# A change to a kernel

A Trainium2 kernel in Tile. Each change is traced through the code before it is run; then its result is given, and at the end why.

## The inputs

From the reference program:

~~~python
D_MODEL = 2048
BATCH = 1
SEQ = 256
DEPTH = 1
HEAD_DIM = 64
N_HEADS_TOTAL = D_MODEL // HEAD_DIM
N_HEADS_A = N_HEADS_TOTAL // 4
N_KV_A = N_HEADS_A // 4
N_HEADS_B = N_HEADS_TOTAL // 4
N_HEADS_C = N_HEADS_TOTAL // 2
BLOCK = 128
WINDOW_A = 128
DILATED_PAIRS = ((128, 1), (512, 4), (2048, 16))
N_BUCKETS = 32
T5_MAX_DIST = 2048
D_FF = 256 * (-(-(8 * D_MODEL // 3) // 256))
CONV_WIDTH = 3
EPS = 1e-6
NEG_INF = -1e30
A_Q = N_HEADS_A * HEAD_DIM
A_KV = N_KV_A * HEAD_DIM
B_W = N_HEADS_B * HEAD_DIM
C_W = N_HEADS_C * HEAD_DIM
IN_WIDTH = A_Q + 2 * A_KV + 3 * B_W + 3 * C_W
MIX_WIDTH = A_Q + B_W + C_W
DEPTH_2 = 2
GRID_W = 64
CTX_LEN = 256
N_MIXERS = 2
N_POOL_LAYERS = (DEPTH_2 + N_MIXERS - 1) // N_MIXERS
N_MLA_LAYERS = DEPTH_2 // N_MIXERS
POOL_WIDTH = D_MODEL
POOL_GROUPS = 4
POOL_GROUP_DIM = POOL_WIDTH // POOL_GROUPS
POOL_WINDOWS = (2, 4, 8, 16)
MLA_HEADS = 16
Q_LORA_RANK = 512
KV_LORA_RANK = 512
QK_NOPE_DIM = 128
QK_ROPE_DIM = 64
V_HEAD_DIM = 128
def setup_inputs(seed=0):
    out = dict(first_inputs(seed))
    for name, value in second_inputs(seed + 1).items():
        if name != "x":
            out[name + "_2"] = value
    return out
def setup_inputs(seed=0):
    import zlib
    import numpy as np
    out = dict(_drawn_inputs(seed))
    spreads = {}
    factors = {'a_q_gain': 6.169,
     'a_k_gain': 7.846,
     'a_sinks': 40.955,
     'c_q_gain': 4.794,
     'c_k_gain': 5.183,
     'mix_out_gain': 3.412,
     'ffn_norm': 4.783,
     'conv_b': 4.823,
     'ada_b_2': 35.284,
     'pool_b_grp_2': 64.0,
     'mla_q_norm_2': 34.713,
     'ctx_2': 2.82,
     'pre_norm_2': 5.004,
     'post_norm_2': 8.0,
     'pool_scale_2': 8.0,
     'mla_kv_norm_2': 8.0}
    for name, (base, spread) in spreads.items():
        noise = np.random.default_rng([zlib.crc32(name.encode()), seed]).standard_normal(out[name].shape)
        drawn = base * np.exp(spread * noise) if base else spread * noise
        out[name] = __import__('jax').numpy.asarray(drawn.astype(out[name].dtype))
    for name, factor in factors.items():
        out[name] = (out[name] * factor).astype(out[name].dtype)
    return out
~~~

## The kernel

This version passes the check below. Parts that the changes do not touch are left out, as marked.

~~~python
import math
from collections import deque
from contextlib import ExitStack
import numpy as np
import concourse.bass as bass
import concourse.tile as tile
from concourse import mybir
from concourse._compat import with_exitstack
F32 = mybir.dt.float32
F32R = mybir.dt.float32r
AF = mybir.ActivationFunctionType
ALU = mybir.AluOpType
AX = mybir.AxisListType
PSUM = bass.MemoryType.PSUM
P = 128
S = 256
D = 2048
# ... lines 18 to 27 left out
ROPE_BASE = 10000.0
MLA_H = 16
LORA = 512
MLA_SCALE = (128 + 64) ** -0.5
POOL_WINDOWS = (2, 4, 8, 16)
FFN_SEGS = (12, 10, 12, 10)
WO_K = list(range(8, 16)) + list(range(4, 8)) + list(range(0, 4))
WO_ORDER = [(u, cg) for cg in range(2) for u in range(4)] + [(u, cg) for u in range(4, 8) for cg in range(2)]
_VEC = [
    ("c", 16), ("c_ctx", 16), ("attn_norm", 16), ("aq", 1), ("ak", 1), ("cq", 1), ("ck", 1),
    ("mix", 16), ("ada_b", 96), ("ffn_norm", 16), ("conv_b", 88), ("conv_w", 264),
    ("pre", 32), ("b_grp", 16), ("pool_scale", 16), ("q_norm", 4), ("kv_norm", 4),
    ("post", 32),
]
VOFF, _n = {}, 0
for _name, _rows in _VEC:
    VOFF[_name] = _n
    _n += _rows
NVEC = -(-_n // P) * P
NVT = NVEC // P
NG, AU, AD, AP = (2, 3, -1, (2, 3))
SF, A2, E0, E1, PS, SKP, DBL = (0, 0, 1, 1, 16, (), (20, 24, 28, 38, 42, 46, 56, 60))
class Weights:
    RAW, SPL = 5, 3
    LEAD, SLEAD = 8, 2
    def __init__(self, nc, pool, units):
        self.nc, self.pool, self.units = nc, pool, units
        self.raw, self.hi, self.lo = {}, {}, {}
        self.halves, self.rest = False, None
        self.i = 0
        self.loaded = 0
        self.split = 0
    def _load(self, u):
        key, src, ab, kind = self.units[u]
        t = self.pool.tile([P, 1024], F32, tag="wraw", name=f"wr{u}", bufs=self.RAW)
        n = ab[0] * ab[1]
        self.raw[u] = t
        if len(src.shape) == 4:
            dst = t[:, :n].rearrange("p (a h b) -> p a h b", a=src.shape[1], h=src.shape[2])
            for i in range(src.shape[1]):
                self.nc.sync.dma_start(dst[:, i], src[:, i])
        else:
# ... lines 70 to 130 left out
class Pipe:
    def __init__(self, every=1):
        self.queue, self.active, self.done, self.every = deque(), [], False, every
    def run(self):
        t = 0
        while self.queue or self.active or not self.done:
# ... lines 137 to 142 left out
            if self.queue and t % self.every == 0:
                item = self.queue.popleft()
                self.active.append([item, 1])
# ... lines 146 to 149 left out
class Kernel:
# ... lines 151 to 164 left out
    def name(self, s):
        self.uid += 1
        return f"{s}_{self.uid}"
    def bank(self, b):
        return self.psum.tile([P, 512], F32, tag=f"b{b}", name=self.name(f"b{b}"))
# ... lines 170 to 174 left out
    def transpose(self, out, in_):
        self.nc.tensor.transpose(out, in_, self.ident)
# ... lines 177 to 182 left out
        else:
            e = e[:, : r.shape[1]]
        g.tensor_tensor(r, r, e, op=ALU.pow)
    def later(self, gen):
        self.bg.append(gen)
        if self.lastly in self.bg:
            self.bg.remove(self.lastly)
            self.bg.append(self.lastly)
        return gen
    def steps(self, n=1):
        for _ in range(n):
            for g in list(self.bg):
                try:
                    next(g)
                except StopIteration:
                    self.bg.remove(g)
    def tick(self, n=1):
        while (self.W.peek() or ("",))[0] == "ada":
            self.ada_unit()
        if SF:
            self.steps(n)
        while (self.W.peek() or ("",))[0] == "adv":
            self.ada_unit()
        if not SF:
            self.steps(n)
    def finish(self, *gens):
        while any(g in self.bg for g in gens) if gens else self.bg:
            self.steps()
    def xs(self, bank, xh, xl, wh, wl, first, last):
        mm = self.nc.tensor.matmul
        mm(bank, xh, wh, start=first, stop=False)
        mm(bank, xh, wl, start=False, stop=False)
        mm(bank, xl, wh, start=False, stop=last)
    def to_T(self, src, kts, gain, dst, banks, shift=None, each=2, made=None):
        waiting = []
        for i in range(0, len(kts) + each, each):
            parts = []
            for j, kt in enumerate(kts[i : i + each]):
                pt = self.bank(banks[(i + j) % len(banks)])
                for tt in range(2):
                    self.transpose(pt[:, tt * P : tt * P + P], src(tt)[:, (i + j) * P : (i + j + 1) * P])
                parts.append((pt, kt))
            if waiting:
                self.split_T([p for p, _ in waiting], [k for _, k in waiting], gain, dst, shift)
                if made is not None:
                    made.update(k for _, k in waiting)
            waiting = parts
            yield
    def split_T(self, parts, kts, gain, dst, shift=None):
        nc = self.nc
        ts = []
        for ps, kt in zip(parts, kts):
# ... lines 235 to 239 left out
            ts.append(t)
# ... lines 241 to 253 left out
    def setup(self):
        nc, io = self.nc, self.io
        self.cp = self.pool("const")
        self.psum = self.pool("psum", space=PSUM)
        self.big = self.pool("big")
        self.wp = self.pool("weights")
        cp = self.cp
        self.T = self.big.tile([P, KD, 2, 2, S], F32R, name="T")
        self.cst = cp.tile([P, NCST], F32, name="cst")
        nc.scalar.dma_start(self.cst[:, 0:128], io["cst"][:, 0:128])
        self.wka = self.pool("wka")
        self.x0_st = ExitStack()
        self.x0p = self.pool("x0", self.x0_st)
        fv = self.x0p.tile([P, NVT, P], F32, name="fv")
        fvec = io["fvec"].rearrange("(a p) c -> p a c", p=P)
        nc.scalar.dma_start(fv[:, 0], fvec[:, 0])
        nc.scalar.preload_act_table_set("natural_log_exp_and_others")
        self.ident = self.cst[:, 0:128]
        self.triU = self.cst[:, 128:256]
        self.ones = self.cst[:, 256:384]
        self.maskB = self.cst[:, 384:768]
        self.sel = self.cst[:, 768:770]
        self.nhalf = cp.tile([P, 32], F32, name="nhalf")
        nc.gpsimd.memset(self.nhalf, -0.5)
        self.cT = cp.tile([P, KD, 32], F32, name="cT")
        nc.gpsimd.memset(self.cT, 0.0)
        self.cols = cp.tile([P, NVEC], F32, name="cols")
        self.adaC = cp.tile([P, 2, 48, 2], F32, name="adaC")
        self.ssq = self.wka.tile([P, 2, 4], F32, name="ssq")
        self.junk = self.wka.tile([P, 512], F32, name="junk")
        self.x0 = self.x0p.tile([P, 2, D], F32, name="x0")
        xv = io["x"].rearrange("(t p) d -> p t d", p=P)
        self.W = Weights(nc, self.wp, _units(io))
        for c in range(4):
            sl = slice(c * 512, c * 512 + 512)
            nc.sync.dma_start(self.x0[:, :, sl], xv[:, :, sl])
            self.W.load(c + 1)
        nc.scalar.dma_start(fv[:, 1:], fvec[:, 1:])
        self.nsink = cp.tile([P, 8], F32, name="nsink")
        nc.gpsimd.dma_start(self.nsink, io["a_sinks"].partition_broadcast(P))
        self.tab = self.x0p.tile([33, 24], F32, name="tab")
        self.G = self.x0p.tile([33, 2, 384], F32, name="G")
# ... lines 296 to 298 left out
        nc.gpsimd.dma_start(self.cst[:, 128:], io["cst"][:, 128:])
# ... lines 300 to 305 left out
    def ada_unit(self):
# ... lines 307 to 309 left out
        if key[0] == "adv":
            return self.ada_vector(key, w)
        _, l, cg, q = key
        if q == 0:
            while not self.b7_free:
                self.steps()
# ... lines 316 to 323 left out
    def ada_vector(self, key, w):
        nc = self.nc
        _, l, cg, k = key
        if k == 0:
            while not self.acc_free:
                self.steps()
# ... lines 330 to 342 left out
    def ada_sum(self, l, cg, acc):
        for _ in range(3):
# ... lines 345 to 349 left out
        for v in range(2):
            for j in range(4):
                self.nc.tensor.matmul(
                    ps[32 * j : 32 * j + 32, v * 256 : v * 256 + 256], self.ones[:, 0:32], acc[:, v, j * 256 : j * 256 + 256],
# ... lines 354 to 371 left out
    def ada_bias(self, l, cg, n, t, b=None):
# ... lines 373 to 380 left out
    def ada_cols(self, l, cg, ps):
# ... lines 382 to 395 left out
        nc.vector.tensor_reduce(
            t, pt[:, :256].rearrange("p (b q r) -> p b r q", b=2, q=4)[:, :, 0:2, :], axis=AX.X, op=ALU.add
# ... lines 398 to 413 left out
    def hankel(self, dst, h0, n):
        src = self.scr[h0 : h0 + n, :]
        ap = bass.AP(src.tensor, src.offset, [[1, P], [384, n], [1, 256]])
        self.nc.gpsimd.dma_start(dst, ap)
    def mixing(self):
# ... lines 419 to 434 left out
        def x0_rstd():
# ... lines 436 to 439 left out
            nc.vector.tensor_reduce(r0, ss, axis=AX.X, op=ALU.add)
# ... lines 441 to 445 left out
        def group(key, cols, ku, nku):
            ids = [2 * mmb[0], 2 * mmb[0] + 1]
            mmb[0] ^= 1
            banks = [self.bank(i) for i in ids]
            for u in range(nku):
                while u * ku + ku - 1 not in x_ready:
                    self.steps()
                wh, wl = W.next((key, u))
                for tt in range(2):
                    for i in range(ku):
                        k = u * ku + i
                        self.xs(
                            banks[tt][:, :cols],
                            self.T[:, k, 0, 0, tt * P : tt * P + P], self.T[:, k, 1, 0, tt * P : tt * P + P],
                            wh[:, i, :], wl[:, i, :], k == 0, k == KD - 1,
                        )
                self.tick()
            return ids, banks
        xg = self.later(x0_T())
        self.steps()
        W.split_to(1)
        self.steps()
        W.split_to(2)
        self.steps()
        self.later(self.start)
        rg = self.later(x0_rstd())
        first = group("cq0", 512, 2, 8)
        self.finish(xg, rg)
# ... lines 474 to 482 left out
        gq = ap.tile([P, 2], F32, name="gq")
        nc.vector.tensor_scalar(gq[:, 0:1], self.vec("cq", 0), 0.125, None, op0=ALU.mult)
        nc.vector.tensor_scalar(gq[:, 1:2], self.vec("aq", 0), 0.125, None, op0=ALU.mult)
# ... lines 486 to 496 left out
        def chunk_T(banks, gain, scale, dst):
            qn = self.work("qn", [2, 512], bufs=1)
            ids, bk = banks
            if gain is not None:
                sq = self.work("sq", [2, 512], bufs=1)
                ss = self.work("qss", [2, 8])
                for tt in range(2):
                    nc.scalar.activation(sq[:, tt, :], bk[tt], AF.Square)
                yield
                for tt in range(2):
                    nc.vector.tensor_reduce(ss[:, tt, :], hd(sq[:, tt, :]), axis=AX.X, op=ALU.add)
                head_rstd(ss, 8)
                yield
                yield
                for tt in range(2):
                    nc.vector.tensor_tensor(
                        hd(qn[:, tt, :]), hd(bk[tt]), ss[:, tt, :].unsqueeze(2).to_broadcast([P, 8, HD]), op=ALU.mult
                    )
            else:
                for tt in range(2):
                    nc.scalar.activation(qn[:, tt, :], bk[tt], AF.Copy, scale=r0[:, tt : tt + 1])
            yield
            pts = [self.bank(i) for i in ids]
            for i, pt in enumerate(pts):
                for b in range(2):
                    for tt in range(2):
                        c = (2 * i + b) * P
                        self.transpose(pt[:, b * S + tt * P : b * S + tt * P + P], qn[:, tt, c : c + P])
            yield
            for i, pt in enumerate(pts):
                o = dst[:, 2 * i : 2 * i + 2, :]
                nc.scalar.activation(
                    o, pt.rearrange("p (b t) -> p b t", b=2), AF.Copy, scale=gain if gain is not None else scale
                )
# ... lines 531 to 537 left out
        def soft_items(nheads, kT_of, qT, v_of, H, y_of, y0, sink, after):
            sh = {}
            def item(h):
# ... lines 541 to 544 left out
                def s0():
                    kT = kT_of(h)
                    s = st_["s"] = self.bank(4)
                    mm(s[:, 0:256], qT[r, h // 2, 128:256], kT[r, 0:256], start=True, stop=True)
                    mm(s[:, 256:384], qT[r, h // 2, 0:128], kT[r, 0:128], start=True, stop=True)
# ... lines 550 to 609 left out
        def stick_items(qT, kT, V, y, after):
            sh = {}
            def item(h):
# ... lines 613 to 615 left out
                def s0():
                    s = st_["s"] = self.bank(4)
                    mm(s[:, 0:256], kT[r, p, 0:128], qT[r, p, 0:256], start=True, stop=True)
                    mm(s[:, 256:384], kT[r, p, 128:256], qT[r, p, 128:256], start=True, stop=True)
# ... lines 620 to 631 left out
                def s4():
                    R, na = self.bank(5), st_["na"]
                    st_["R"] = R
                    mm(R[:, 256:384], self.triU, na[:, 256:384], start=True, stop=True)
                    mm(R[:, 0:128], self.triU, na[:, 0:128], start=True, stop=True)
                    mm(R[:, 128:256], self.triU, na[:, 128:256], start=True, stop=False)
                    mm(R[:, 128:256], self.ones, na[:, 256:384], start=False, stop=True)
# ... lines 639 to 662 left out
        def norm_mix(y, w, k0):
# ... lines 664 to 670 left out
            nc.vector.tensor_reduce(r, ss[:, :, : w // 512], axis=AX.X, op=ALU.add)
# ... lines 672 to 677 left out
            for k in range(k0, k0 + n, 2):
# ... lines 679 to 692 left out
                items.append([None] * 4 + [s4, s5])
            pipe.queue.extendleft(reversed(items))
        def qkv(nm):
            return (
                ap.tile([P, 4, S], F32, tag="qT", name=nm + "qT", bufs=2),
# ... lines 698 to 706 left out
        for ch in range(2):
            qT, kT, V = qkv(f"c{ch}")
            g1 = self.later(chunk_T(group("cq1", 512, 2, 8) if ch else first, gq[:, 0:1], None, qT))
            g2 = self.later(chunk_T(group(f"ck{ch}", 512, 2, 8), self.vec("ck", 0), None, kT))
            g3 = self.later(chunk_V(group(f"cv{ch}", 512, 2, 8), V))
            items = soft_items(
                8, lambda h, kT=kT: kT[:, h // 2, :], qT, lambda h, V=V: lambda i: V[:, i, h * HD : (h + 1) * HD],
                H_C[:, 8 * ch : 8 * ch + 8, :], lambda: yC, 512 * ch, None,
                (lambda: self.later(norm_mix(yC, 1024, 8))) if ch else None,
            )
            self.later(queue_after([g1, g2, g3], items))
        qT, kT, V = qkv("b")
        g1 = self.later(chunk_T(group("bq", 512, 2, 8), None, 0.125, qT))
        g2 = self.later(chunk_T(group("bk", 512, 2, 8), None, 1.0, kT))
        g3 = self.later(chunk_V(group("bv", 512, 2, 8), V))
        self.later(queue_after([g1, g2, g3], stick_items(qT, kT, V, yB, lambda: self.later(norm_mix(yB, 512, 4)))))
        qT, kT, V = qkv("a")
        kT = kT[:, 0:2, :]
        V = V[:, :, 0:128]
        ids, bk = group("akv", 256, 4, 4)
        def a_kv():
            ss = self.work("qss", [2, 8])
            sq = self.work("sq", [2, 512], bufs=1)
            kn = self.work("qn", [2, 2, 128], bufs=1)
            for tt in range(2):
                nc.scalar.activation(sq[:, tt, :128], bk[tt][:, :128], AF.Square)
                nc.scalar.activation(V[:, tt, :], bk[tt][:, 128:256], AF.Copy, scale=r0[:, tt : tt + 1])
            yield
            for tt in range(2):
                nc.vector.tensor_reduce(ss[:, tt, :2], hd(sq[:, tt, :128]), axis=AX.X, op=ALU.add)
            head_rstd(ss, 2)
            yield
            for tt in range(2):
                for sw in range(2):
                    src, r = hd(bk[tt][:, :128]), ss[:, tt, :2]
                    if sw:
                        src, r = src[:, ::-1, :], r[:, ::-1]
                    nc.vector.tensor_tensor(
                        hd(kn[:, sw, tt, :]), src, r.unsqueeze(2).to_broadcast([P, 2, HD]), op=ALU.mult
                    )
            yield
            pt = self.bank(ids[0])
            for sw in range(2):
                for tt in range(2):
                    self.transpose(pt[:, sw * S + tt * P : sw * S + tt * P + P], kn[:, sw, tt, :])
            yield
            nc.scalar.activation(kT, pt.rearrange("p (b t) -> p b t", b=2), AF.Copy, scale=self.vec("ak", 0))
        g2 = self.later(a_kv())
        g1 = gq_ = self.later(chunk_T(group("aq", 512, 2, 8), gq[:, 1:2], None, qT))
        ya = []
        def y_a():
            if not ya:
                assert 15 in ready
                ya.append(ap.tile([P, 2, 1024], F32, tag="yC", name="yA"))
            return ya[0]
        items = soft_items(
            8, lambda h: kT[:, 0 if h // 4 == h % 2 else 1, :], qT,
            lambda h: lambda i: V[:, i, (h // 4) * HD : (h // 4 + 1) * HD],
            H_A, y_a, 0, nsink, lambda: self.later(norm_mix(ya[0], 512, 0)),
        )
        self.later(queue_after([g1, g2], items))
        for hf in range(2):
            banks = {}
            for n, (u, cg) in enumerate(WO_ORDER):
                ks = WO_K[2 * u : 2 * u + 2]
                while not set(ks) <= ready:
                    self.steps()
                if hf == 0 and n == 0:
                    self.XR = self.xr_pool.tile([P, 2, D], F32, tag="xr", name="XR")
                    nc.gpsimd.dma_start(self.XR, xv)
                W.halves = hf == 0 and u < 6
                if hf == 0 and u == 6 and cg == 0:
                    pipe.done = True
                    self.finish()
                    st.close()
                if u == 0:
                    if hf == 0:
                        ids = [2 * (mmb[0] ^ cg) + tt for tt in range(2)]
                        if cg:
                            self.finish(gq_)
                    else:
                        ids = [4 + 2 * cg + tt for tt in range(2)]
                    for tt in range(2):
                        banks[cg, tt] = self.bank(ids[tt])
                wh, wl = W.next(("wo", hf, u, cg))
                for tt in range(2):
                    for i, k in enumerate(ks):
                        self.xs(
                            banks[cg, tt],
                            self.T[:, k, 0, 1, tt * P : tt * P + P], self.T[:, k, 1, 1, tt * P : tt * P + P],
                            wh[:, i, :], wl[:, i, :], u == 0 and i == 0, u == 7 and i == 1,
                        )
                        if hf == 0 and u < 6 and (tt, i) in (((0, 0), (1, 0)) if n < 4 else ((0, 0), (0, 1), (1, 0))):
                            self.steps()
                            W.flush()
                self.tick()
            g = self.later(self.residual([(2 * hf + cg, tt, banks[cg, tt]) for cg in range(2) for tt in range(2)], True))
            self.later(self.x1_T(hf, g))
    def residual(self, parts, squares):
        nc = self.nc
        prev = []
        for i in range(0, len(parts) + 2, 2):
# ... lines 809 to 811 left out
            if squares:
                for c, tt, _ in prev:
# ... lines 814 to 817 left out
        while after in self.bg:
# ... lines 819 to 833 left out
    def ffn(self):
# ... lines 835 to 842 left out
        def row_scale():
# ... lines 844 to 847 left out
            nc.vector.tensor_reduce(ss, self.ssq, axis=AX.X, op=ALU.add)
# ... lines 849 to 851 left out
            for tt in range(2):
                d = self.work("ct", [S], bufs=7)
                nc.vector.tensor_scalar(d[:, :P], self.ident, ss[:, tt : tt + 1], None, op0=ALU.mult)
                ds.append(d)
            yield
            ps = self.bank(6)
            for tt, d in enumerate(ds):
                nc.tensor.matmul(ps[:, tt * P : tt * P + P], self.ones, d[:, :P], start=True, stop=True)
# ... lines 860 to 862 left out
        def conv(banks, f, us):
            ts = []
            for b in banks:
                t = self.work("ct", [S], bufs=7)
                nc.scalar.copy(t, b[:, 256:512])
                ts.append(t)
# ... lines 869 to 875 left out
            for i, t in enumerate(ts):
                u = self.work("cu", [S], bufs=10)
                nc.scalar.activation(u, t, AF.Identity, scale=self.vec("conv_w", 176 + f + i), bias=self.vec("conv_b", f + i))
                us.append(u)
# ... lines 880 to 908 left out
        for si, n in enumerate(FFN_SEGS):
# ... lines 910 to 913 left out
            for a in range(0, n, 2):
                keep = []
                for half in range(2):
                    banks = [bank() for i in range(2)]
                    for u in range(4):
                        while 4 * u + 3 not in self.h_ready:
                            self.steps()
                        wh, wl = W.next(("up", f0 + a, half, u))
# ... lines 922 to 933 left out
                    if half == 0:
# ... lines 935 to 937 left out
            for hf in range(2):
                banks = {}
                for u in range(n // 2):
                    self.finish(made[u])
# ... lines 942 to 957 left out
        while any(o is not g for o in self.bg):
            self.steps()
        st.close()
    def ctx_norm(self, st):
# ... lines 962 to 968 left out
        for c in range(5):
            if c < 4:
                nc.sync.dma_start(xc[:, :, cols[c]], ctx[:, :, cols[c]])
                for _ in range(4):
# ... lines 973 to 977 left out
        nc.vector.tensor_reduce(r, ss, axis=AX.X, op=ALU.add)
# ... lines 979 to 985 left out
        while not all((0, i) in self.ada_ready for i in range(16)):
# ... lines 987 to 1005 left out
    def pooling(self):
# ... lines 1007 to 1011 left out
        def products(banks, key, rhs, nk, sl=slice(0, 512), steps=1, ready=None):
            for u in range(nk // 4):
                while ready is not None and 4 * u + 3 not in ready:
                    self.steps()
# ... lines 1016 to 1024 left out
                self.tick(steps)
# ... lines 1026 to 1034 left out
        def lat_norm():
            while self.x2_done in self.bg:
                yield
            nc.vector.tensor_reduce(ss, self.ssq, axis=AX.X, op=ALU.add)
# ... lines 1039 to 1055 left out
        first = [pair() for half in range(2)]
        for half in range(2):
            products(first[half], ("pc", 0, half), h_of, KD, slice(256, 512), 2)
        products(first[0], ("pu", 0, 0), h_of, KD, slice(0, 256), 2, n_ready)
        self.finish(g)
# ... lines 1061 to 1072 left out
        def pool_step(banks, g, pT, i0):
# ... lines 1074 to 1076 left out
            for bank in banks:
# ... lines 1078 to 1080 left out
                us.append(u)
            yield
            for u in us:
# ... lines 1084 to 1091 left out
                nc.vector.tensor_tensor(s[:, :, :left], s[:, :, :left], self.edge(g, 0, left), op=ALU.mult)
                if right:
                    nc.vector.tensor_tensor(s[:, :, S - right : S], s[:, :, S - right : S], self.edge(g, 8, right), op=ALU.mult)
                p = self.work("pp", [2, S], bufs=2)
                nc.vector.scalar_tensor_tensor(p, s[:, :, :S], 1.0 / w, u[:, :, 8 : 8 + S], op0=ALU.mult, op1=ALU.subtract)
                ps.append(p.rearrange("p h t -> p (h t)"))
# ... lines 1098 to 1134 left out
        for g in range(4):
            pT = pp.tile([P, 4, 2, 512], F32R, tag="pT", name=f"pT{g}")
            gens = []
            for half in range(2):
                if g == 0:
                    banks = first[half]
                    if half:
                        products(banks, ("pu", 0, half), h_of, KD, slice(0, 256))
                else:
                    banks = pair()
                    products(banks, ("pu", g, half), h_of, KD)
                gens.append(self.later(pool_step(banks, g, pT, 2 * half)))
            for half in range(2):
                banks = pair()
                products(banks, ("pg", g, half), h_of, KD)
                gens.append(self.later(gate_step(banks, 4 * g + 2 * half)))
            self.finish(*gens)
            if g == 3:
                og = self.later(to_out())
            for half in range(2):
                banks = [self.bank(4 + 2 * half + i) for i in range(2)] if g == 3 else pair()
                products(banks, ("pr", g, half), lambda k, h: pT[:, k, h, :], 4, steps=3 if g == 3 else 1)
                gens.append(self.later(grp_step(banks, 4 * g + 2 * half)))
# ... lines 1158 to 1166 left out
        def close_layer(v, before):
# ... lines 1168 to 1170 left out
            nc.vector.tensor_reduce(rv, ssq[:, 2 * v : 2 * v + 2, :], axis=AX.X, op=ALU.add)
# ... lines 1172 to 1189 left out
            nc.vector.tensor_reduce(rv, r2[:, 2 * v : 2 * v + 2, :], axis=AX.X, op=ALU.add)
# ... lines 1191 to 1203 left out
            yield from self.to_T(
                lambda t: y[:, 2 * v + t, :], list(range(KD)), lambda k: g1[v][:, k : k + 1],
# ... lines 1206 to 1208 left out
        def xs_unit(banks, tts, wh, wl, u, half=False):
            for tt in tts:
# ... lines 1211 to 1217 left out
                if half and tt % 2 == 0:
                    self.steps()
        for cg in range(2):
            banks = {tt: self.bank(4 * cg + tt) for tt in range(4)}
            for u in range(8):
                while not {2 * u, 2 * u + 1} <= out_ready:
                    self.steps()
# ... lines 1225 to 1227 left out
                if cg == 0 and u == 1:
                    self.finish(og, *gens)
# ... lines 1230 to 1245 left out
            if cg == 0:
                self.finish(gr)
# ... lines 1248 to 1252 left out
        self.later(sum_now())
        assert all((1, i) in self.ada_ready for i in range(16))
        g1 = [self.mod_cols(1, v, f"g1{v}") for v in range(2)]
        done = []
        for v in range(2):
            for cg in (2, 3):
                banks = {2 * v + t: self.bank(4 * v + 2 * (cg - 2) + t) for t in range(2)}
                for u in range(8):
                    wh, wl = W.next(("po", cg, v, u))
                    xs_unit(banks, (2 * v, 2 * v + 1), wh, wl, u, True)
                    self.tick()
                while not self.acc_free:
                    self.steps()
                self.acc_at = None
                g = self.later(evac(banks, cg))
            done.append(self.later(close_layer(v, g)))
        self.layer0 = done
        self.pool_st = st
    def edge(self, g, o, n):
        c = 770 + 16 * g + o
        return self.cst[:, c : c + n].unsqueeze(1).to_broadcast([P, 2, n])
    def gate_rows(self, l, v, dst, banks):
        nc = self.nc
        gp = self.work("gpc", [KD], bufs=2)
        o = VOFF["post"] + KD * l
        nc.vector.tensor_mul(gp, self.adaC[:, l, 32:48, v], self.cols[:, o : o + KD])
        prev = None
        for c in range(5):
            ds = []
            if c < 4:
                for k in range(4 * c, 4 * c + 4):
                    if k % 2 == 0:
                        t = self.work("tsh", [256], bufs=4)
                    d = t[:, k % 2 * P : k % 2 * P + P]
                    nc.vector.tensor_scalar(d, self.ident, gp[:, k : k + 1], None, op0=ALU.mult)
                    ds.append(d)
            if prev:
                ps = self.bank(banks[c % len(banks)])
                for b, d in enumerate(prev):
                    nc.tensor.matmul(ps[:, b * P : b * P + P], self.ones, d, start=True, stop=True)
# ... lines 1293 to 1295 left out
    def mla(self):
        nc, io, W, T = self.nc, self.io, self.W, self.T
        mm = nc.tensor.matmul
        def lat_pair(key, rhs, nk, banks, half=False):
            for u in range(nk // 4):
                wh, wl = W.next(key + (u,))
                for i in range(2):
# ... lines 1303 to 1308 left out
                    if half and i == 0:
                        self.steps()
                self.tick()
        cq_banks = [self.bank(2), self.bank(3)]
        self.finish(self.layer0[0])
        for u in range(8):
            wh, wl = W.next(("mq", u))
            for tt in range(2):
# ... lines 1317 to 1320 left out
                if tt == 0:
                    self.steps()
            self.tick()
        g_banks = {}
        for f, ids in ((0, (0, 1)), (2, (6, 7))):
            g_banks[f] = [self.bank(i) for i in ids]
            lat_pair(("mg", f), lambda k: T[:, k, :, 0, :], KD, g_banks[f], True)
        self.finish()
# ... lines 1329 to 1338 left out
        def wq(tag, shape, bufs=2):
# ... lines 1340 to 1372 left out
        def gates(fs, banks=None):
            for f in fs:
                b = [self.bank(i) for i in banks[f]] if banks else pair()
                lat_pair(("mg", f), lambda k: T[:, k, :, 0, :], KD, b)
# ... lines 1377 to 1388 left out
        self.finish(cq)
        for cg in range(2):
            if cg:
                self.finish()
            banks = [self.bank(4 * (1 - cg) + i) for i in range(4)]
            for u in range(8):
                wh, wl = W.next(("mkv", cg, u))
# ... lines 1396 to 1407 left out
        def rope_T(out, x, n):
# ... lines 1409 to 1412 left out
            for _ in range(4):
# ... lines 1414 to 1453 left out
        self.finish(kv)
        while len(self.ada_ready) < 48:
            self.steps()
# ... lines 1457 to 1487 left out
        def k_nope(j):
            banks = pair()
            wh, wl = W.next(("uk", j))
            for i in range(2):
# ... lines 1492 to 1497 left out
                if i == 0:
                    self.steps()
# ... lines 1500 to 1508 left out
        def values_of(j):
            banks = pair()
            wh, wl = W.next(("uv", j))
            for tt in range(4):
# ... lines 1513 to 1516 left out
                if tt == 1:
                    self.steps()
            self.tick()
            while done[0] < 2 * (j - VB + 1):
                self.steps()
# ... lines 1522 to 1525 left out
        def started(n):
            while begun[0] < n:
                self.steps()
        def head(h):
# ... lines 1530 to 1541 left out
            def s1():
                d["nm"] = wq("nm", [2], 3)
                for tt, s in enumerate(d["s"]):
                    nc.vector.tensor_reduce(d["nm"][:, tt : tt + 1], s, axis=AX.X, op=ALU.max, negate=True)
            def s2():
                d["den"] = wq("den", [2], 3)
                d["pr"] = [ap.tile([P, 512], F32, tag="mp", name=f"mp{h}_{tt}", bufs=4) for tt in range(2)]
# ... lines 1549 to 1564 left out
            def keep(g):
                o = d["pT", g] = ap.tile([P, 2, S], F32, tag="mpT", name=f"mpT{h}_{g}", bufs=3)
# ... lines 1567 to 1608 left out
        self.steps()
        for hf in range(2):
            if hf:
                pipe.done = True
                self.finish()
# ... lines 1614 to 1625 left out
                def row_scale():
                    nc.vector.tensor_reduce(r, ssq, axis=AX.X, op=ALU.add)
                    self.rstd(r, D)
            banks = {(cg, tt): None for cg in range(2) for tt in range(2)}
            for u in range(8):
                while not {2 * u, 2 * u + 1} <= ready:
                    self.steps()
                for cg in range(2):
# ... lines 1634 to 1637 left out
                    for tt in range(2):
# ... lines 1639 to 1645 left out
                        if not hf and tt == 0:
                            self.steps()
                    if hf and u == 0 and cg == 0:
                        self.finish(gr)
                    if hf and u == 7:
                        self.finish()
                        for _ in y_evac(banks, 1, cgs=(cg,), then=row_scale if cg else None):
# ... lines 1653 to 1673 left out
                    nc.scalar.activation(y[:, tt, sl], y[:, tt, sl], AF.Copy, scale=r[:, tt : tt + 1])
                    nc.gpsimd.tensor_tensor(y[:, tt, sl], y[:, tt, sl], x2[:, tt, sl], op=ALU.add)
                else:
                    nc.vector.scalar_tensor_tensor(
                        y[:, tt, sl], y[:, tt, sl], r[:, tt : tt + 1], x2[:, tt, sl], op0=ALU.mult, op1=ALU.add
                    )
        for c in (0, 2, 3, 1):
            for tt in range(2):
                sl = slice(c * 512, c * 512 + 512)
                (nc.sync if tt else nc.scalar).dma_start(ov[:, tt, sl], y[:, tt, sl])
        st.close()
def _consts():
    f = np.float32
    ident = np.eye(P, dtype=f)
    i = np.arange(P)
    triU = (i[:, None] >= i[None, :]).astype(f)
    ones = np.ones((P, P), f)
    c = np.arange(S)
    m0 = np.where(c[None, :] <= i[:, None], NEG, 0.0).astype(f)
    m1 = np.where(i[None, :] <= i[:, None], NEG, 0.0).astype(f)
    sel = np.zeros((P, 2), f)
    for q in range(4):
        sel[32 * q, 0] = sel[32 * q + 1, 1] = 1.0
    edge = np.ones((4, 16), f)
    for g, w in enumerate(POOL_WINDOWS):
        left, right = w // 2, w - 1 - w // 2
        for t in range(left):
            edge[g, t] = f(w) / f(right + 1 + t)
        for j in range(right):
            edge[g, 8 + j] = f(w) / f(w - 1 - j)
    edge = np.broadcast_to(edge.reshape(1, 64), (P, 64))
    cst = np.concatenate([ident, triU, ones, m0, m1, sel, edge], axis=1)
    d = np.arange(384) - 127
    dd = np.maximum(d, 0)
    half = NBUCK // 2
    large = half + (
        np.log(np.maximum(dd, 1).astype(f) / f(half)) / f(math.log(T5_MAX / half)) * f(NBUCK - half)
    ).astype(np.int32)
    bucket = np.where(dd < half, dd, np.minimum(large, NBUCK - 1))
    n_c = (dd <= 128).astype(f) + (dd % 4 == 0) + (dd % 16 == 0)
    n_a = (dd <= 127).astype(f)
    hot = np.zeros((33, 2, 384), f)
    for g, n in enumerate((n_a, n_c)):
        ok = (d >= 0) & (d < S) & (n > 0)
        hot[bucket, g, np.arange(384)] = ok
        hot[32, g] = np.where(ok, np.log(np.maximum(n, 1)), NEG)
    return cst.astype(f), hot.reshape(33, 768)
def _rope():
    f = np.float32
    t = np.arange(S)
    n = ROPE // 4
    freqs = f(ROPE_BASE) ** (-np.arange(n, dtype=f) / f(n))
    d = np.arange(P) % ROPE
    place = np.where((d < ROPE // 2)[:, None], (t // GRID_W)[None, :], (t % GRID_W)[None, :]).astype(f)
    ang = (place * freqs[d % n][:, None]).astype(f)
    sign = np.where(np.arange(P) % 32 < 16, f(-1), f(1))[:, None]
    return np.concatenate([np.cos(ang), sign * np.sin(ang)], axis=1).astype(f)
_CST, _HOT = _consts()
_ROPE = _rope()
NCST = _CST.shape[1]
def _units(io):
    main, ada, adv = [], deque(), deque()
    def cols(key, w, c0, c, kn, nk):
        for u in range(nk // kn):
            src = w[u * kn * P : (u + 1) * kn * P, c0 : c0 + c].rearrange("(k p) c -> p k c", p=P)
            main.append(((key, u), src, (kn, c), "split"))
    def modulation(l, cg):
        for q in range(4):
            src = io["ada_w"][l, q * 512 : (q + 1) * 512, cg * 256 : (cg + 1) * 256]
            ada.append((("ada", l, cg, q), src.rearrange("(k p) c -> p k c", p=P), (4, 256), "raw"))
    def modulation_by_rows(l, cg):
        for k in range(KD):
            src = io["ada_w"][l, k * P : (k + 1) * P, cg * 256 : (cg + 4) * 256]
            adv.append((("adv", l, cg, k), src.rearrange("(k p) c -> p k c", p=P), (1, 1024), "raw"))
    for cg in range(16 - 4 * NG):
        modulation(0, cg)
    for cg in range(16 - 4 * NG, 16, 4):
        modulation_by_rows(0, cg)
    for cg in range(0, 8, 4):
        modulation_by_rows(1, cg)
    for l, cg in ((0, 16), (0, 20), (1, 8), (1, 12), (1, 16), (1, 20)):
        modulation_by_rows(l, cg)
    w = io["w_in"]
    for key, c0, c, kn in (
        ("cq0", 2304, 512, 2), ("ck0", 3328, 512, 2), ("cv0", 4352, 512, 2),
        ("cq1", 2816, 512, 2), ("ck1", 3840, 512, 2), ("cv1", 4864, 512, 2),
        ("bq", 768, 512, 2), ("bk", 1280, 512, 2), ("bv", 1792, 512, 2), ("akv", 512, 256, 4), ("aq", 0, 512, 2),
    ):
        cols(key, w, c0, c, kn, KD)
    w = io["w_out"]
    for hf in range(2):
        for u, cg in WO_ORDER:
            k, c = WO_K[2 * u], (2 * hf + cg) * 512
            main.append((("wo", hf, u, cg), w[k * P : (k + 2) * P, c : c + 512].rearrange("(k p) c -> p k c", p=P), (2, 512), "split"))
    n_attn = len(main)
    w = io["w_up"]
    f0 = 0
    for si, n in enumerate(FFN_SEGS):
        for a in range(0, n, 2):
            for half in range(2):
                for u in range(4):
                    c = half * DFF + (f0 + a) * P
                    main.append((("up", f0 + a, half, u), w[u * 512 : (u + 1) * 512, c : c + 256].rearrange("(k p) c -> p k c", p=P), (4, 256), "split"))
        for hf in range(2):
            for u in range(n // 2):
                for cg in range(2):
                    r, c = (f0 + 2 * u) * P, (2 * hf + cg) * 512
                    main.append((("down", si, hf, u, cg), io["w_down"][r : r + 256, c : c + 512].rearrange("(k p) c -> p k c", p=P), (2, 512), "split"))
        f0 += n
    def feat(key, w, c0, nk):
        for u in range(nk // 4):
            main.append((key + (u,), w[u * 512 : (u + 1) * 512, c0 : c0 + 256].rearrange("(k p) c -> p k c", p=P), (4, 256), "split"))
    n_ffn = len(main)
    w = io["pool_w_in"]
    for g in range(4):
        for half in range(2):
            if g == 0:
                feat(("pc", 0, half), w, 256 * half, KD)
        for half in range(2):
            feat(("pu", g, half), w, 512 * g + 256 * half, KD)
        for half in range(2):
            feat(("pg", g, half), w, D + 512 * g + 256 * half, KD)
        for half in range(2):
            feat(("pr", g, half), io["pool_w_grp"][g], 256 * half, 4)
    n_pool = len(main)
    def rows2(key, w, u, c):
        main.append((key, w[u * 256 : u * 256 + 256, c : c + 512].rearrange("(k p) c -> p k c", p=P), (2, 512), "split"))
    for cg in range(2):
# ... lines 1802 to 1804 left out
        for cg in (2, 3):
# ... lines 1806 to 1809 left out
    def gates(fs):
        for f in fs:
            feat(("mg", f), w, 1088 + f * P, KD)
    gates(range(0, 4, 2))
    n_mla = len(main)
    gates(range(4, 8, 2))
    for cg in range(2):
        for u in range(8):
            main.append((("mkv", cg, u), w[u * 256 : u * 256 + 256, 512 + cg * 288 : 800 + cg * 288].rearrange("(k p) c -> p k c", p=P), (2, 288), "split"))
    gates(range(8, KD, 2))
    wq = io["mla_w_uq"].rearrange("(k p) (h c) -> p k h c", p=P, c=192)
    wk = io["mla_w_ukv"].rearrange("(k p) (h c) -> p k h c", p=P, c=256)
    for j in range(8):
        if j % 2 == 0:
            main.append((("uqr", j // 2, 0), wq[:, :, 2 * j : 2 * j + 4, 128:192], (4, 256), "split"))
        main.append((("uk", j), wk[:, :, 2 * j : 2 * j + 2, 0:128], (4, 256), "split"))
        main.append((("uqn", j, 0), wq[:, :, 2 * j : 2 * j + 2, 0:128], (4, 256), "split"))
        main.append((("uv", j), wk[:, :, 2 * j : 2 * j + 2, 128:256], (4, 256), "split"))
    for hf in range(2):
        for u in range(8):
            for cg in range(2):
                rows2(("mo", hf, u, cg), io["mla_w_out"], u, (2 * hf + cg) * 512)
    ends = [sum(FFN_SEGS[: i + 1]) - 2 for i in range(len(FFN_SEGS))]
    out = []
    for i, m in enumerate(main):
        out.append(m)
        if n_attn + 2 <= i < n_ffn - 4:
            up, (_, f, half, u) = m[0][0] == "up", m[0][:4]
            if len(adv) > 96 and (u == AU and f > 0 and (f not in ends or E0 and not half) if up else m[0][4] and (half and u > AD or E1 and not half and u < 2)):
                out.append(adv.popleft())
            elif ada and (u in AP or u == A2 and f < 22 if up else m[0][4]):
                out.append(ada.popleft())
        elif n_ffn + PS <= i < n_pool and i - n_ffn not in SKP and len(adv) > 32:
            out.append(adv.popleft())
            if i - n_ffn in DBL:
                out.append(adv.popleft())
        elif n_pool + 2 <= i < n_pool + 16:
            for _ in range(2 if i - n_pool in (4, 7) else 1):
                out.append(adv.popleft())
        elif m[0][0] in ("mg", "mkv") and n_mla <= i and adv and (i - n_mla) % 2 == 0:
            out.append(adv.popleft())
    assert not ada and not adv, (len(ada), len(adv))
    return out
@with_exitstack
def tile_kernel(ctx: ExitStack, tc: tile.TileContext, *aps):
    nc = tc.nc
    io = dict(zip(_INS, aps))
    ctx.enter_context(tc.manual_schedule())
    K = Kernel(ctx, tc, io, aps[len(_INS)])
    K.start = K.setup()
    next(K.start)
    K.mixing()
    K.ffn()
    K.spill = tc.dram_tile([S, D], F32, name="x2s")
    K.pooling()
    K.mla()
_INS = [
    "x", "ctx", "w_in", "w_out", "w_up", "w_down", "ada_w", "pool_w_in", "pool_w_grp", "pool_w_out",
    "mla_w_in", "mla_w_uq", "mla_w_ukv", "mla_w_out", "rel_bias_table", "a_sinks", "fvec", "cst", "onehot", "rope",
]
def _arrays(inputs):
    i = {k: np.asarray(v) for k, v in inputs.items()}
    two = lambda a: np.concatenate([a.reshape(-1), a.reshape(-1)])
    parts = {
        "c": i["c_2"], "c_ctx": i["c_ctx_2"], "attn_norm": i["attn_norm"], "aq": two(i["a_q_gain"]),
# ... lines 1875 to 1880 left out
    flat = [parts[n].reshape(-1) for n, _ in _VEC]
    n = sum(a.size for a in flat)
    flat.append(np.zeros(NVEC * P - n, np.float32))
    return {
# ... lines 1885 to 1888 left out
        "rel_bias_table": i["rel_bias_table"], "a_sinks": i["a_sinks"][0], "fvec": np.concatenate(flat).reshape(NVEC, P), "cst": _CST, "onehot": _HOT, "rope": _ROPE,
    }
def kernel(**inputs):
# ... lines 1892 to 1896 left out
    for name in _INS:
        a = np.ascontiguousarray(made[name])
        arrays[f"in_{name}"] = a
        args.append(nc.dram_tensor(f"in_{name}", a.shape, mybir.dt.from_np(a.dtype), kind="ExternalInput").ap())
    args.append(nc.dram_tensor("out_x", (S, D), F32, kind="ExternalOutput").ap())
# ... lines 1902 to 1905 left out
~~~

## The check

Each version is built for the chip and then run in the instruction-level simulator with its race detector on. The run must end, and the outputs must be finite and agree with the reference within bounds. A version can fail by a data race, a semaphore race, a deadlock, NaN or inf, wrong values, a read of memory that it has not written, or a refusal by the build. The simulator fills memory that was never written with NaN and refuses most reads of bytes that still belong to an earlier tile. Tile gives a tile its slot at its first write; tiles of one tag take their slots in the order in which the code first writes them, while other ready work may be reordered; a deadlock over slots is found when the kernel is built.

## Change 1, to the kernel above

~~~diff
--- before.py
+++ after.py
@@ -723,6 +723,7 @@
         qT, kT, V = qkv("a")
         kT = kT[:, 0:2, :]
         V = V[:, :, 0:128]
+        g1 = self.later(chunk_T(group("aq", 512, 2, 8), gq[:, 1:2], None, qT))
         ids, bk = group("akv", 256, 4, 4)
         def a_kv():
             ss = self.work("qss", [2, 8])
@@ -752,7 +753,6 @@
             yield
             nc.scalar.activation(kT, pt.rearrange("p (b t) -> p b t", b=2), AF.Copy, scale=self.vec("ak", 0))
         g2 = self.later(a_kv())
-        g1 = gq_ = self.later(chunk_T(group("aq", 512, 2, 8), gq[:, 1:2], None, qT))
         ya = []
         def y_a():
             if not ya:
@@ -783,7 +783,7 @@
                     if hf == 0:
                         ids = [2 * (mmb[0] ^ cg) + tt for tt in range(2)]
                         if cg:
-                            self.finish(gq_)
+                            self.finish(g2)
                     else:
                         ids = [4 + 2 * cg + tt for tt in range(2)]
                     for tt in range(2):
@@ -1757,7 +1757,7 @@
     for key, c0, c, kn in (
         ("cq0", 2304, 512, 2), ("ck0", 3328, 512, 2), ("cv0", 4352, 512, 2),
         ("cq1", 2816, 512, 2), ("ck1", 3840, 512, 2), ("cv1", 4864, 512, 2),
-        ("bq", 768, 512, 2), ("bk", 1280, 512, 2), ("bv", 1792, 512, 2), ("akv", 512, 256, 4), ("aq", 0, 512, 2),
+        ("bq", 768, 512, 2), ("bk", 1280, 512, 2), ("bv", 1792, 512, 2), ("aq", 0, 512, 2), ("akv", 512, 256, 4),
     ):
         cols(key, w, c0, c, kn, KD)
     w = io["w_out"]
~~~

### Trace

1. Hunks in order.
 - Hunk 1 puts `group("aq", 512, 2, 8)` and its `chunk_T` (tags qn, sq, qss; its PSUM pair; qT) before `group("akv", 256, 4, 4)`.
 - Hunk 2 deletes the old call and the name `gq_`.
 - Hunk 3 makes the cg=1 guard `self.finish(g2)`.
 - Hunk 4 swaps aq and akv in the weight stream.

2. Does the stream still match its consumers? `W.next((key, u))` now asks for aq 0..7, then akv 0..3. `_units` emits ("aq", 0, 512, 2), which is 8 units of (2,512), then ("akv", 512, 256, 4), which is 4 units of (4,256). Each unit is 1024 columns, so the [P, 1024] raw tile is unchanged. The total of 12 units and the position of `n_attn` are the same. Closed.

3. Is any name missing? `gq_` had one other use, in the replaced guard. `g1`, `g2` and `gq` all exist before `queue_after([g1, g2], items)`. `ids, bk` still come from akv, and `a_kv` closes over those. The aq generator receives its own pair as an argument. Closed.

4. Which banks does each group take? `ids = [2 * mmb[0], 2 * mmb[0] + 1]` and then `mmb[0] ^= 1`. The initial value of `mmb` is not printed; take 0. There are eleven groups. The first nine (cq0 to bv) leave mmb = 1. Formerly akv took 2,3 and aq took 0,1; now aq takes 2,3 and akv takes 0,1, leaving mmb = 1. In the output projection `2 * (mmb[0] ^ cg) + tt` gives 2,3 for cg=0 and 0,1 for cg=1. The other starting value only exchanges the pairs: cg=0 always takes the pair of the group before last. That is now aq.

5. Do the single-buffer work tiles collide? `qn` and `sq` have bufs=1. `chunk_T` writes sq on step 1, reads it on step 2, writes qn on step 4 and reads it in the transposes of step 5. `g1` is ahead of `g2` in `bg`. `a_kv` writes sq on its first step, which is step 5 of `g1`, after `g1` has issued its transposes in that round. It writes kn two rounds later. The order of first writes agrees with the order of last reads; closed.

6. Is akv safe for cg=1? `a_kv` needs five steps. With cg=0, n = 0..3 each perform two `self.steps()` calls plus a tick, 12 steps. `self.finish(g2)` also stands before `self.bank(ids[tt])`. Closed.

7. Is aq finished with banks 2,3 when cg=0 takes them? At cg=0 there is no `finish`. The old occupant, `a_kv`, had the aq group's 8 ticks for its 5 steps. Now `chunk_T` with a gain needs 6:
 - step 1: squares
 - step 2: reduce and `head_rstd`
 - step 3: the second bare yield
 - step 4: qn from bk
 - step 5: `pts = [self.bank(i) for i in ids]` and transposes
 - step 6: evacuation to qT

 akv has `nku` = 4, hence 4 ticks. No ada unit precedes `n_attn + 2`, so a tick adds no extra step through that path. After the group `g1` has done step 4 only.

8. Can another line supply step 5? `while not set(ks) <= ready: self.steps()` does so if keys 8 and 9 are not ready. Those come from the C heads' `norm_mix`, started after ch 1; bq, bk and bv give 24 ticks and aq and akv 12 more. Pipe's spacing and the soft stages are left out, so readiness at this point cannot be proved. The schedule begins with `WO_K` 8..15 precisely as the earliest-finished rows, which makes no wait plausible.

9. What follows with no wait? `banks[0, tt]` is created on b2 and b3, and the first `xs` writes b2. Its slot is free because qn has read bk. Then `self.steps()` runs step 5: new tiles on b2 and b3, with transposes into them. If each tag holds one slot, as eight tags b0..b7 on eight banks imply, the transposes need b2 released. That release follows `residual`, after u=7 of the same accumulation. Those later matmuls sit behind the transposes on TensorE, whose matmuls, the Trainium skill states, start and complete in program order. Under `manual_schedule` this is a cycle over the slot. With one or more waiting steps, the transposes precede the `xs` writes and the cycle is absent.

10. Weighing: the stream, names, work tiles and cg=1 guard close. The cg=0 pair has lost its margin, with 4 ticks against 6 steps, and no printed guard replaces it. Only an unproved wait on `ready` can save it. A deadlock over bank 2 found at build is the likelier outcome; if that wait occurs, the version passes.

Verdict before the run: it deadlocks (chance of passing: 36 in 100).

### Result

The version deadlocked.

~~~text
DeadlockException: Deadlock detected!
Tile b2_210_2529 (needed by I-2531, InstMatmult from kernel.py::176) is waiting for a slot of tag 'b2' of pool 'psum' (bufs=1); all of that tag's slots are held by b2_206_2506.
Tile wr92_2594 (needed by I-2595, InstDMACopy from kernel.py::70) is waiting for a slot of tag 'wraw' of pool 'weights' (bufs=5); all of that tag's slots are held by wr87_2301, wr88_2354, wr89_2414, wr90_2462, wr91_2512.
If the tiles on a line above must be live at the same time, raise bufs= for their tag or give some of them another tag.
  line 1902, in kernel: with tile.TileContext(nc) as tc:
~~~

## Trying a fix

Steps 7 and 9 found it: `b2_210` is the `chunk_T` transpose tile (line 176), while `b2_206` is the cg=0 accumulator; `wr92` queues behind. cg=0 needs `finish(g1)`. Also, `a_kv` reads `ids` after the projection rebinds it, so its pair needs its own name.

~~~diff
--- before.py
+++ after.py
@@ -725,5 +725,5 @@
         V = V[:, :, 0:128]
         g1 = self.later(chunk_T(group("aq", 512, 2, 8), gq[:, 1:2], None, qT))
-        ids, bk = group("akv", 256, 4, 4)
+        kv_ids, bk = group("akv", 256, 4, 4)
         def a_kv():
             ss = self.work("qss", [2, 8])
@@ -747,5 +747,5 @@
                     )
             yield
-            pt = self.bank(ids[0])
+            pt = self.bank(kv_ids[0])
             for sw in range(2):
                 for tt in range(2):
@@ -783,6 +783,5 @@
                     if hf == 0:
                         ids = [2 * (mmb[0] ^ cg) + tt for tt in range(2)]
-                        if cg:
-                            self.finish(g2)
+                        self.finish(g2 if cg else g1)
                     else:
                         ids = [4 + 2 * cg + tt for tt in range(2)]
~~~

The aq transposes and evacuation now precede the cg=0 accumulators. `a_kv` has run only two of its five steps by then, so without `kv_ids` its fourth would ask for bank 2, a second deadlock hidden by the first. It now keeps the akv pair, drained before cg=1. The left-out work tiles remain a risk, but no printed line makes a new cycle, so passing is likely. Chance of passing: 85 in 100.

The patched version passed the check.

The run confirms that `self.finish(g2 if cg else g1)` removes the cycle; no version was run on a chip. It cures the fault and keeps aq before akv. Given up are aq's transposes and evacuation running after the first cg=0 matmuls. `kv_ids` was not tested alone, so the forecast's hidden second deadlock rests on the code. The two steps counted for `a_kv` assume that left-out lines 531 to 537 add none to `chunk_T`.

## Why change 1 failed

The deciding rule is that a generator which still has to write a new tile on a bank tag with one slot must do so before a long accumulation takes that slot, if the accumulation's later matmuls stand behind that write; `bufs=1` in the message confirms the single slot. Before the change, cg=0 inherited akv's pair after aq's eight ticks had covered the five steps of `a_kv`, and `finish(gq_)` guarded cg=1. The same eight ticks let `a_kv` read `ids` before the projection rebound it, since a Python closure reads the current value.

On a chip. The build stops while the instructions are being ordered, so no program exists and nothing reaches a chip.

The trace in hindsight. The verdict before the run was right, and by the real cause: steps 7 and 9 decided it and hold. Step 8 rested on left-out lines about `ready`; the deadlock settles that no wait there supplied the fifth step. Step 4's assumed `mmb` start of 0 fits the tag `b2`. The holder is not the aq group's own tile: 2506 and 2529 leave no room for aq's 96 matmuls.

Step 3 closed the names too early. `a_kv` closes over the variable `ids`, which the projection rebinds to the cg=0 pair. With akv last, its fourth step comes after that, so step 6's claim that akv is safe misses this late read.

To carry over. When two producers that alternate bank pairs are swapped, recompute which pair the next long accumulation inherits, and count the steps its background generator still needs before that accumulation's first write. Where too few steps come in between, put a `finish` on that generator before the accumulation takes its pair. Check also that a delayed generator's closure variables are not rebound before it reads them.
